# A change to a kernel

A Trainium2 kernel in Tile for eight cores. Each change is traced through the code before it is run; then its result is given, and at the end why.

## The inputs

From the reference program:

~~~python
D_MODEL = 2048
BATCH = 1
SEQ = 256
DEPTH = 2
CHUNK = 64
EPS = 1e-6
M_HEADS = 8
M_DV = D_MODEL // 2 // M_HEADS
M_DK = M_DV // 2
M_CONV = 4
G_HEADS = 4
G_DV = D_MODEL // 2 // G_HEADS
G_DK = G_DV // 2
G_RANK = 16
G_TAU = 16.0
S5_GROUP = 16
S5_GROUPS = D_MODEL // S5_GROUP
S5_STATE = 64
D_FF = ((8 * D_MODEL) // 3 + 127) // 128 * 128
FFN_CONV = 3
M_QK = M_HEADS * M_DK
M_V = M_HEADS * M_DV
G_QK = G_HEADS * G_DK
G_V = G_HEADS * G_DV
SPLITS = (M_QK, M_QK, M_V, M_V, M_HEADS, M_HEADS, G_QK, G_QK, G_V, G_V, G_RANK)
SPLIT_IDX = tuple(np.cumsum(SPLITS)[:-1].tolist())
IN_WIDTH = sum(SPLITS)
MIX_WIDTH = M_V + G_V
N_EVEN = (DEPTH + 1) // 2
N_ODD = DEPTH // 2
kernel_name = "hybrid_mlstm_gla_s5_streaming_encoder"
~~~

## The kernel

This version passes the check below. Parts that the changes do not touch are left out, as marked.

~~~python
import contextlib
import itertools
import math
import ml_dtypes
import numpy as np
from concourse import mybir
import concourse.bass as bass
ALL = ("core_a", "core_b", "hbm")
GROUPS = [list(range(8))]
BF = mybir.dt.bfloat16
F32 = mybir.dt.float32
ALU = mybir.AluOpType
ACT = mybir.ActivationFunctionType
EPS = 1e-6
FW = 688
TWO_PI = 2.0 * math.pi
MAGIC = 1.5 * 2.0 ** 23
SIN_SCALE = 6.283185
ALIAS = {"es1": "an", "es2": "an2", "fin0": "u0"}
LNEXP = "natural_log_exp_and_others"
SILU = "silu_and_others"
GELU = "gelu_apprx_tanh_and_others"
# ... lines 23 to 42 left out
    same = blk[:, None] == blk[None, :]
# ... lines 44 to 57 left out
OFFB = dict(ident=0, bd16=128, diag=256, inter=384)
OFF = dict(ident=0, neg=128, c64=256, tau=320)
NCONST = 325
def kernel(tc, ins, outs):
    nc = tc.nc
    x, out = ins["x"], outs[0]
    pid = nc.partition_id()
# ... lines 65 to 71 left out
    with es:
        wp = es.enter_context(tc.sbuf_pool(name="wp", bufs=1))
        sp = es.enter_context(tc.sbuf_pool(name="sp", bufs=1))
        tp = es.enter_context(tc.sbuf_pool(name="tp", bufs=3))
        pp = es.enter_context(tc.psum_pool(name="pp", bufs=1))
        class Ov:
            def __init__(self, pool):
                self.pool, self.pos, self.at = pool, {}, {}
            def __call__(self, chain, shape, dt, name):
                n = int(np.prod(shape[1:])) * (2 if dt == BF else 4)
                key = ALIAS.get(name, name)
                if key not in self.at:
                    self.at[key] = self.pos.get(chain, 0)
                    self.pos[chain] = self.at[key] + (n + 63) // 64 * 64
                return self.pool.tile(shape, dt, name=name, offset=self.at[key], tag="%s_%s" % (chain, name))
        ov1 = Ov(es.enter_context(tc.sbuf_pool(name="ov1", bufs=1)))
        ov2 = Ov(es.enter_context(tc.sbuf_pool(name="ov2", bufs=1)))
        def ps(shape, dt=F32, ring="b"):
            return pp.tile(shape, dt, name="p" + ring, tag="p" + ring, bufs=5 if ring == "a" else 3)
        V, S, G, T, Q = nc.vector, nc.scalar, nc.gpsimd, nc.tensor, nc.sync
        onesb = sp.tile([128, 128], BF, name="onesb")
        V.memset(onesb[:], 1.0)
        onesf = sp.tile([128, 128], F32, name="onesf")
# ... lines 95 to 98 left out
        cth = sp.tile([128, 512], BF, name="cth")
        S.dma_start(out=cth[:], in_=k_half[:, :])
        pr0 = sp.tile([16, 128], BF, name="pr0")
        S.dma_start(out=pr0[:], in_=ins["norm_mix"][0].rearrange("(a b) -> a b", b=128))
        ct = sp.tile([128, NCONST], F32, name="ct")
        S.dma_start(out=ct[:], in_=k_full[:, :])
        S.preload_act_table_set(LNEXP)
        def cst(n, w):
            return ct[:, OFF[n]:OFF[n] + w]
        def csth(n):
            return cth[:, OFFB[n]:OFFB[n] + 128]
        identb = csth("ident")
        Ez = sp.tile([128, 2, 4, 8, 2, 16], BF, name="Ez")
        Fz = sp.tile([128, 2, 5, 8, 2, 16], BF, name="Fz")
        G.memset(Ez[:], 0.0)
        G.memset(Fz[:], 0.0)
        lamr8 = sp.tile([8, 3, 128], BF, name="lamr8")
        ld8 = sp.tile([8, 2], BF, name="ld8")
        braw = ov2("P", [8, 2, 2048], BF, "braw")
        cl = ov2("P", [128, 2, 2, 64], BF, "cl")
        pr1 = sp.tile([128, 128], BF, name="pr1")
        pr = sp.tile([128, 128], BF, name="pr")
        pr2 = sp.tile([128, 128], BF, name="pr2")
# ... lines 122 to 124 left out
        G.dma_start(out=pr1[0:8, :], in_=ins["m_conv_w"][0].rearrange("k (h c) -> k h c", h=2)[:, :, bass.ds(pm * 128, 128)])
        G.dma_start(out=pr1[8:10, :], in_=ins["m_conv_b"][0].rearrange("(h c) -> h c", h=2)[:, bass.ds(pm * 128, 128)])
        bif = sp.tile([8, 2], BF, name="bif")
        G.dma_start(out=bif[:, 0:1], in_=ins["m_b_igate"].rearrange("o h -> h o"))
        G.dma_start(out=bif[:, 1:2], in_=ins["m_b_fgate"].rearrange("o h -> h o"))
        selm = ov1("M", [8, 256], F32, "selm")
        G.dma_start(out=selm[:], in_=k_selm[bass.ds(pm * 8, 8), :])
        gwg = sp.tile([16, 128], BF, name="gwg")
        G.dma_start(out=gwg[:], in_=ins["g_w_gate"][0, :, bass.ds(pm * 128, 128)])
        G.dma_start(out=pr1[14:15, :], in_=ins["g_b_gate"][:, bass.ds(pm * 128, 128)])
        G.dma_start(out=pr1[10:12, :], in_=ins["m_head_norm"][0, bass.ds(pm * 256, 256)].rearrange("(a b) -> a b", b=128))
        G.dma_start(out=pr1[12:14, :], in_=ins["g_head_norm"][0, bass.ds(pm * 256, 256)].rearrange("(a b) -> a b", b=128))
        G.dma_start(out=lamr8[:, 0, :], in_=ins["s5_lambda_re"][0].rearrange("(j h) n -> j (h n)", h=2))
        G.dma_start(out=lamr8[:, 1, :], in_=ins["s5_lambda_im"][0].rearrange("(j h) n -> j (h n)", h=2))
        G.dma_start(out=ld8[:], in_=ins["s5_log_dt"][0].rearrange("(j h) -> j h", h=2))
        G.dma_start(out=braw[:, 0], in_=ins["s5_b_re"][0].rearrange("(j h) n q -> j (h n q)", h=2))
        G.dma_start(out=braw[:, 1], in_=ins["s5_b_im"][0].rearrange("(j h) n q -> j (h n q)", h=2))
        G.dma_start(out=cl[:, 0], in_=ins["s5_c_re"][0].rearrange("(d g) p n -> (g p) d n", d=2))
        G.dma_start(out=cl[:, 1], in_=ins["s5_c_im"][0].rearrange("(d g) p n -> (g p) d n", d=2))
        wbig = wp.tile([128, 12288], BF, name="wbig")
        wqk = wbig[:, 0:4096].rearrange("p (k f) -> p k f", f=256)
        wvo = wbig[:, 4096:12288].rearrange("p (k f) -> p k f", f=512)
        wex = sp.tile([128, 16, 16], BF, name="wex")
        win = ins["w_in"]
        xown = ov1("M", [128, 2, 256], BF, "xown")
        KC = 4
# ... lines 151 to 160 left out
        wo = wp.tile([128, 16, 256], BF, name="wo", tag="wo")
        Q.dma_start(out=wo[:], in_=ins["w_out"][0].rearrange("(k p) f -> p k f", p=128))
        PN = dict(nf0=0, nf1=2, nm1=4, nfin=6, d=8, bglu=10)
        G.dma_start(out=pr[0:4, :], in_=ins["norm_ffn"].rearrange("l (a b) -> (l a) b", b=128))
        G.dma_start(out=pr[4:6, :], in_=ins["norm_mix"][1, bass.ds(pid * 256, 256)].rearrange("(a b) -> a b", b=128))
        G.dma_start(out=pr[6:8, :], in_=ins["norm_final"].rearrange("(a b) -> a b", b=128))
        G.dma_start(out=pr[8:10, :], in_=ins["s5_d"][0].rearrange("(a b) -> a b", b=128))
        G.dma_start(out=pr[10:12, :], in_=ins["s5_b_glu"][0].rearrange("(a b) -> a b", b=128))
        fwv = ins["ffn_conv_w"].rearrange("l k (h c) -> (l k) h c", h=2)
        fbv = ins["ffn_conv_b"].rearrange("l (h c) -> l h c", h=2)
        for hf in range(2):
            for (src, n, r0) in ((fwv, 6, hf * 40), (fbv, 2, hf * 40 + 30)):
                G.dma_start(out=pr2[r0:r0 + 5 * n, :], in_=src[:, hf, bass.ds(pid * FW, 640)].rearrange("l (a b) -> l a b", b=128))
                r1 = 80 if n == 6 else 86
                G.dma_start(out=pr2[r1:r1 + n, hf * 64:hf * 64 + 48], in_=src[:, hf, bass.ds(pid * FW + 640, 48)])
        def cpar(l, kk, kind, i, q=slice(0, 128)):
            if kind == 2:
                c = 80 + l * 3 + kk if kk < 3 else 86 + l
            else:
                c = kind * 40 + ((l * 3 + kk) * 5 if kk < 3 else 30 + l * 5) + i
            return pc2[q, c:c + 1]
        W0_ = ins["ffn_w_up"]
        wA = wp.tile([128, 16, 512], BF, name="wA")
        wB = wp.tile([128, 16, 512], BF, name="wB")
        wC = wp.tile([128, 16, 384], BF, name="wC")
        G.memset(wC[:, :, 176:192], 0.0)
        G.memset(wC[:, :, 240:256], 0.0)
        def load_up(l, which, part=slice(None)):
            pieces = {"A": ((wA, 0, 0, 256), (wA, 256, 5504, 256)),
                      "B": ((wB, 0, 256, 256), (wB, 256, 5760, 256)),
                      "C": ((wC, 0, 512, 176), (wC, 256, 5504 + 512, 128), (wC, 192, 5504 + 640, 48))}[which][part]
            for (dst, o, c, w) in pieces:
                Q.dma_start(out=dst[:, :, o:o + w], in_=W0_[l, :, bass.ds(pid * FW + c, w)].rearrange("(k p) f -> p k f", p=128))
        load_up(0, "A")
        load_up(0, "B", slice(0, 1))
        epst = sp.tile([128, 1], F32, name="epst")
        V.memset(epst[:], EPS)
        halfpi = sp.tile([128, 1], F32, name="halfpi")
        V.memset(halfpi[:], math.pi / 2)
        def columns(name, rows):
            c = sp.tile([128, 128], F32, name=name)
            t_ = ps([128, 128], BF)
            T.transpose(t_[:], rows[:], identb)
            V.tensor_copy(c[:], t_[:])
            return c
        pc1 = sp.tile([128, 128], F32, name="pc1")
        rs0 = sp.tile([128, 2], F32, name="rs0")
        ss0 = sp.tile([128, 2], F32, name="ss0")
        pc0 = sp.tile([128, 16], F32, name="pc0")
        mix = [sp.tile([128, 256], BF, name="mix%d" % j) for j in range(2)]
        h = [sp.tile([128, 256], F32, name="h%d" % j) for j in range(2)]
# ... lines 212 to 216 left out
        def P(n, i=0):
            if n in PN1:
                return pc1[:, PN1[n] + i:PN1[n] + i + 1]
            return pc[:, PN[n] + i:PN[n] + i + 1]
        def rstd_from(dst, src, n, p=128):
            S.activation(dst, src, ACT.Ln, bias=epst[0:p, :], scale=1.0 / n)
            S.activation(dst, dst, ACT.Exp, scale=-0.5)
        def pin(ins):
            tc.keep_in_program_order(ins)
# ... lines 226 to 251 left out
        def params():
            t_ = ps([128, 128], BF)
            T.transpose(t_[:], pr1[:], identb)
            V.tensor_copy(pc1[:], t_[:])
        clb = ov2("P", [128, 4, 2, 64], BF, "clb")
        def residual():
            V.tensor_copy(lamr8[:, 2, :].rearrange("p (h n) -> p h n", h=2), ld8[:].unsqueeze(2).broadcast_to([8, 2, 64]))
            V.tensor_copy(clb[:], cl[:].rearrange("p r d n -> p (r d) n").unsqueeze(2).broadcast_to([128, 4, 2, 64]))
            t_ = ps([128, 2, 256], BF)
            for j in range(2):
                for tt in range(2):
                    T.transpose(t_[:, j, tt * 128:(tt + 1) * 128], xown[:, tt, j * 128:(j + 1) * 128], identb)
            for j in range(2):
                S.copy(h[j][:], t_[:, j])
        def project(hook):
# ... lines 267 to 270 left out
            def qk_part(k):
                f = dict(start=(k == 0), stop=(k == 15))
                T.matmul(pq[:], lhsT=wqk[:, k, 0:128], rhs=uT[:, k], **f)
                T.matmul(pk[:], lhsT=wqk[:, k, 128:256], rhs=uT[:, k], **f)
            def vo_part(k):
                for tt in range(2):
                    T.matmul(pvo[tt][:], lhsT=uT[:, k, tt * 128:(tt + 1) * 128], rhs=wvo[:, k], start=(k == 0), stop=(k == 15))
            for c in range(4):
# ... lines 279 to 292 left out
                elif c == 3:
# ... lines 294 to 298 left out
                    hook("vo", res)
        def logsig(dst, z, t1, t2):
            V.scalar_tensor_tensor(t1, z, -1.0, z, op0=ALU.mult, op1=ALU.min)
            S.activation(t2, t1, ACT.Exp)
            S.activation(t2, t2, ACT.Ln, bias=1.0)
            V.scalar_tensor_tensor(dst, z, 0.0, t2, op0=ALU.min, op1=ALU.subtract)
        def table(name):
            tc.keep_in_program_order(S.preload_act_table_set(name))
        def finish(ytok, norm):
            t_ = ps([128, 2, 256], BF)
            for j in range(2):
                for tt in range(2):
                    T.transpose(t_[:, j, tt * 128:(tt + 1) * 128], ytok[:, tt, j * 128:(j + 1) * 128], identb)
            for j in range(2):
                lm = V.tensor_scalar(mix[j][:], t_[:, j], P(norm, j), None, op0=ALU.mult)
            with tc.issue_after(lm.ins):
                residual()
        mark = ov1.pos["M"]
        with tc.If(pid < 4) as cmp:
# ... lines 318 to 332 left out
            def hook(at, r):
# ... lines 334 to 350 left out
                elif at == "mid":
# ... lines 352 to 356 left out
                    for hd in range(2):
                        pA = ps([128, 256])
                        T.matmul(pA[:], lhsT=selm[:, hd * 128:(hd + 1) * 128], rhs=M, start=True, stop=True)
                        E = Em_[hd]
# ... lines 361 to 389 left out
            for hd in range(2):
# ... lines 391 to 394 left out
                W0 = tp.tile([128, 256], BF, name="W0", tag="tgs")
                W1 = tp.tile([128, 128], BF, name="W1", tag="tgy", bufs=2)
# ... lines 397 to 420 left out
        with cmp.Else():
# ... lines 422 to 429 left out
            CASES = ((0, 0), (0, 4), (1, 4))
            V.memset(Bz[:, 0:1], 0.0)
            V.memset(z[:, 3], 1.0)
            def hook2(at, r):
                if at == "ext":
# ... lines 435 to 451 left out
                    for n, (st, i0) in enumerate(CASES):
                        ar = tp.tile([128, 4, 128], F32, name="ar", bufs=2)
# ... lines 454 to 475 left out
            for n, (st, i0) in enumerate(CASES):
                kr = tp.tile([128, 4, 128], BF, name="kr", tag="ty")
# ... lines 478 to 481 left out
                W = tp.tile([128, 128], BF, name="W", tag="tgs")
                if i0 // 4 == st:
                    pD = ps([128, 128])
                    T.matmul(pD[:], lhsT=qq[:, 2, st * 128:st * 128 + 128], rhs=qq[:, 1, st * 128:st * 128 + 128], start=True, stop=True)
                    m2 = tp.tile([128, 128], F32, name="m2", tag="tvy", bufs=2)
# ... lines 487 to 506 left out
        def gather(pairs, stream):
            with tc.collective(replica_groups=GROUPS, shared_outs=[d for d, _, _ in pairs], sems=len(pairs), stream=stream) as cc:
                incs = [cc.remote_dma_broadcast_einops(d, s, remote_sem=sem, repeat=pat) for (d, s, pat), sem in zip(pairs, cc.sems)]
                last_sent[:] = [cc.last_trigger]
                for (d, _, _), sem, inc in zip(pairs, cc.sems, incs):
                    cc.wait_inc(sem, inc, acquire=[d])
        AG = "R p a -> S p R a"
        def alltoall(dst, src):
            with tc.collective(replica_groups=GROUPS, shared_outs=[dst[:]], sems=1, stream="m") as cc:
                (recv,) = cc.sems
                inc = cc.remote_dma_broadcast_einops(dst[:], src[:], remote_sem=recv, rearrange="R p S f -> S p R f")
                cc.wait_inc(recv, inc, acquire=[dst[:]])
        def squares(j):
            s_ = sp.tile([128, 256], BF, name="sqb%d" % j)
            S.activation(s_[:], h[j][:], ACT.Square)
            return s_
        def send_rows(sq):
            pr1_ = ps([1, 256])
            for j in range(2):
                T.matmul(pr1_[:], lhsT=onesb[:, 0:1], rhs=sq[j][:], start=(j == 0), stop=(j == 1))
            row = sp.tile([1, 256], F32, name="row_")
            V.tensor_copy(row[:], pr1_[:])
            rows_ = sp.tile([8, 256], F32, name="rows_")
            gather([(rows_[:], row[:], "R p a -> S (R p) a")], "r")
            return rows_
        def rstd_rows(rows_):
            pb = ps([128, 256])
            T.matmul(pb[:], lhsT=onesf[0:8, :], rhs=rows_[:], start=True, stop=True)
            rb = sp.tile([128, 256], F32, name="rb_")
            rstd_from(rb[:], pb[:], 2048.0)
            return rb
        wd = wbig[:].rearrange("p (k f) -> p k f", f=2048)
        ev = [sp.tile([128, 8, 256], BF, name="ev%d" % j) for j in range(2)]
        gather([(ev[j][:], mix[j][:], AG) for j in range(2)], "m")
        with tc.issue_after(last_sent[0].ins):
            G.memset(wd[:, 5], 0.0)
        pc = columns("pc", pr)
        pc2 = columns("pc2", pr2)
        t_ = ps([128, 35, 8], BF)
        for i in range(3):
            T.transpose(t_[:, i], lamr8[:, i], identb[0:8, 0:8])
        for ri in range(2):
            for q in range(16):
                T.transpose(t_[:, 3 + ri * 16 + q], braw[:, ri, q:2048:16], identb[0:8, 0:8])
        s5n = ov2("P", [128, 35, 8], F32, "s5n")
        V.tensor_copy(s5n[:], t_[:])
        tc_ = ps([128, 4, 128], BF)
        for i in range(4):
            T.transpose(tc_[:, i], clb[:, i].rearrange("p h n -> p (h n)"), identb)
        Cn = ov2("P", [128, 2, 8, 16], F32, "Cn")
        for hf in range(2):
# ... lines 558 to 562 left out
        mg = ov2("P", [128, 6, 8], F32, "mg")
# ... lines 564 to 567 left out
        xt = ov2("P", [128, 3, 8], F32, "xt")
        def fract(dst, src, k):
            V.tensor_scalar(k, src, MAGIC, None, op0=ALU.add)
            V.tensor_scalar(k, k, MAGIC, None, op0=ALU.subtract)
            V.tensor_tensor(dst, src, k, op=ALU.subtract)
# ... lines 573 to 576 left out
        an = ov2("P", [128, 552], F32, "an")
        an2 = ov2("P", [128, 552], F32, "an2")
        V.tensor_tensor(an[:, 0:40].rearrange("p (t j) -> p t j", j=8), xt[:, 0:1].broadcast_to([128, 5, 8]), tauc.unsqueeze(2).broadcast_to([128, 5, 8]), op=ALU.mult)
        V.tensor_tensor(an[:, 40:552].rearrange("p (j c) -> p j c", c=64), xt[:, 1].unsqueeze(2).broadcast_to([128, 8, 64]), cst("c64", 64).unsqueeze(1).broadcast_to([128, 8, 64]), op=ALU.mult)
        fract(an[:], an[:], an2[:])
        V.scalar_tensor_tensor(an2[:], an[:], -1.0, an[:], op0=ALU.mult, op1=ALU.max)
        tg = sp.tile([128, 2, 552], F32, name="tg")
        table(SILU)
        S.activation(tg[:, 1], an[:], ACT.Sin, scale=SIN_SCALE)
        S.activation(tg[:, 0], an2[:], ACT.Sin, scale=-SIN_SCALE, bias=halfpi[:])
        table(LNEXP)
        Pw = ov2("P", [128, 2, 5, 8], F32, "Pw")
        dec = sp.tile([128, 8, 64], F32, name="dec")
        cf = ov2("P", [128, 8, 8], F32, "cf")
        Bq = ov2("P", [128, 4, 16, 8], F32, "Bq")
        def powers_and_coefficients():
            for i in range(2):
                V.tensor_tensor(Pw[:, i].rearrange("p t j -> p (t j)"), tg[:, i, 0:40], mg[:, 0:5].rearrange("p t j -> p (t j)"), op=ALU.mult)
            V.tensor_copy(dec[:], mg[:, 5].unsqueeze(2).broadcast_to([128, 8, 64]))
            V.memset(dec[:, :, 0:1], 0.0)
            V.tensor_tensor(cf[:, 0:2], s5n[:, 0:2], s5n[:, 0:2], op=ALU.mult)
            V.tensor_tensor(cf[:, 0], cf[:, 0], cf[:, 1], op=ALU.add)
            V.reciprocal(cf[:, 0], cf[:, 0])
            V.tensor_scalar(cf[:, 1], Pw[:, 0, 1], -1.0, None, op0=ALU.add)
            V.tensor_tensor(cf[:, 2], cf[:, 1], s5n[:, 0], op=ALU.mult)
            V.tensor_tensor(cf[:, 3], Pw[:, 1, 1], s5n[:, 1], op=ALU.mult)
            V.tensor_tensor(cf[:, 4], Pw[:, 1, 1], s5n[:, 0], op=ALU.mult)
            V.tensor_tensor(cf[:, 5], cf[:, 1], s5n[:, 1], op=ALU.mult)
            V.tensor_tensor(cf[:, 2], cf[:, 2], cf[:, 3], op=ALU.add)
            V.tensor_tensor(cf[:, 3], cf[:, 4], cf[:, 5], op=ALU.subtract)
            V.tensor_tensor(cf[:, 2:4], cf[:, 2:4], cf[:, 0:1].broadcast_to([128, 2, 8]), op=ALU.mult)
            cr, ci = (cf[:, i:i + 1].broadcast_to([128, 16, 8]) for i in (2, 3))
            br, bi = s5n[:, 3:19], s5n[:, 19:35]
            V.tensor_tensor(Bq[:, 0], br, cr, op=ALU.mult)
            V.tensor_tensor(Bq[:, 1], bi, ci, op=ALU.mult)
            V.tensor_tensor(Bq[:, 2], br, ci, op=ALU.mult)
            V.tensor_tensor(Bq[:, 3], bi, cr, op=ALU.mult)
            V.tensor_tensor(Bq[:, 0], Bq[:, 0], Bq[:, 1], op=ALU.subtract)
            V.tensor_tensor(Bq[:, 1], Bq[:, 2], Bq[:, 3], op=ALU.add)
        es1 = ov2("P", [128, 4, 8, 16], F32, "es1")
        es2 = ov2("P", [128, 4, 8, 16], F32, "es2")
        fs1 = ov2("P", [128, 5, 8, 16], F32, "fs1")
        fs2 = ov2("P", [128, 5, 8, 16], F32, "fs2")
        be = [Bq[:, i].rearrange("p q j -> p j q").unsqueeze(1).broadcast_to([128, 4, 8, 16]) for i in range(2)]
        ce_ = [Cn[:, i].unsqueeze(1).broadcast_to([128, 5, 8, 16]) for i in range(2)]
        def e_steps():
            pb = [Pw[:, i, 0:4].unsqueeze(3).broadcast_to([128, 4, 8, 16]) for i in range(2)]
            for ri in range(2):
                yield lambda: V.tensor_tensor(es1[:], pb[0], be[ri], op=ALU.mult)
                yield lambda: V.tensor_tensor(es2[:], pb[1], be[1 - ri], op=ALU.mult)
                for hf in range(2):
                    q = slice(hf * 64, hf * 64 + 64)
                    yield lambda: V.tensor_tensor(Ez[q, ri, :, :, hf], es1[q], es2[q], op=(ALU.subtract, ALU.add)[ri])
        def f_part(eng, t):
            if True:
                n = t.stop - t.start
                pb = [Pw[:, i, t].unsqueeze(3).broadcast_to([128, n, 8, 16]) for i in range(2)]
                for ri in range(2):
# ... lines 635 to 638 left out
                    for hf in range(2):
# ... lines 640 to 642 left out
                        else:
                            eng.tensor_scalar(Fz[q, ri, t, :, hf], fs1[q, t], -1.0, None, op0=ALU.mult)
        last_scaled = []
        def send_scaled(j, norm):
            g = tp.tile([128, 256], BF, name="gh")
            last_scaled[:] = [V.tensor_scalar(g[:], h[j][:], P(norm, j), None, op0=ALU.mult)]
            u = ov1("L", [128, 8, 256], BF, "u%d" % j)
            gather([(u[:], g[:], AG)], "mn"[j])
            return u
        def warm(n):
            last = next(i for i in reversed(nc.cur_bb.bb.instructions) if i.engine == mybir.EngineType.PE)
            pw = ps([128, 512])
            with tc.issue_after(last):
                for _ in range(n):
                    T.matmul(pw[:], lhsT=identb, rhs=cth[:], start=True, stop=True)
        def contract(po, wt, c0, kk, act, first, last):
            for i, R in enumerate(range(8)):
                T.matmul(po[:], lhsT=wt[:, R * 2 + kk, c0:c0 + 128], rhs=act[:, R], start=(first and i == 0), stop=(last and i == 7))
        def gated(dst, src):
            return G.tensor_copy(dst, src)
        warm(3)
        gated(wB[0:1, 0, 256:257], ev[1][0:1, 0, 0:1])
        load_up(0, "B", slice(1, 2))
        po = [ps([128, 256], F32, "a") for _ in range(2)]
# ... lines 667 to 669 left out
        for j in range(2):
            contract(po[j], wo, j * 128, 1, ev[1], False, True)
            V.tensor_tensor(h[j][:], h[j][:], po[j][:], op=ALU.add)
            sq.append(squares(j))
            u.append(send_scaled(j, "nf0"))
        warm(12)
        wg = wp.tile([128, 16, 256], BF, name="wg", tag="wo")
        actt = ov1("L", [128, 6, 256], BF, "actt")
        V.memset(actt[:, 5], 0.0)
        UP = [(wA, 0, 0, 0), (wA, 256, 1, 0), (wA, 128, 0, 1), (wA, 384, 1, 1),
              (wB, 0, 0, 2), (wB, 256, 1, 2), (wB, 128, 0, 3), (wB, 384, 1, 3),
              (wC, 128, 2, 0), (wC, 0, 0, 4), (wC, 256, 1, 4)]
        NB = 5
        def load_down(l, gate):
            W = ins["ffn_w_down"]
            gt = gated(wd[0:1, 0, 0:1], gate)
            Q.dma_start(out=wd[:, 0:5], in_=W[l, 0:640].rearrange("(k p) f -> p k f", p=128))
            Q.dma_start(out=wd[0:48, 5], in_=W[l, 640:688])
            return gt
        Em = sp.tile([128, 2, 4, 2, 128], BF, name="Em")
        tapw = sp.tile([128, 2, 4, 128], BF, name="tapw")
        def operators():
            for ri in range(2):
                t_ = ps([128, 8, 128], BF)
                for ta in range(4):
                    for d in range(2):
                        T.transpose(t_[:, ta * 2 + d], Ez[:, ri, ta, d * 4:d * 4 + 4].rearrange("p j h q -> p (j h q)"), identb)
                S.copy(Em[:, ri].rearrange("p t d n -> p (t d) n"), t_[:])
        def tap_operators():
            for d in range(2):
                pt = ps([128, 4, 128])
                for ri in range(2):
                    T.matmul(pt[:], lhsT=Ez[:, ri, 0, d * 4:d * 4 + 4].rearrange("p j h q -> p (j h q)"),
                             rhs=Fz[:, ri, 0:4, d * 4:d * 4 + 4].rearrange("p t j h q -> p t (j h q)"), start=(ri == 0), stop=(ri == 1))
                V.tensor_tensor(tapw[:, d], pt[:], csth("bd16").unsqueeze(1).broadcast_to([128, 4, 128]), op=ALU.mult)
                V.scalar_tensor_tensor(tapw[:, d, 0], cst("ident", 128), P("d", d), tapw[:, d, 0], op0=ALU.mult, op1=ALU.add)
        def ffn(l, u, sq, after):
# ... lines 707 to 713 left out
            for i in range(NB):
                pu[i] = ps([128, 256], F32, "a")
                contract(pu[i], UP[i][0], UP[i][1], 0, u[0], True, False)
            rb = rstd_rows(rows_)
            table(SILU)
            for o in (0, 192, 256):
                gated(wC[0:1, 0, o:o + 1], u[1][0:1, 0, 0:1])
# ... lines 721 to 727 left out
            for i, (wt, c0, kind, n) in enumerate(UP):
# ... lines 729 to 732 left out
                a = tp.tile([128, 256], F32, name="a", tag="ta")
# ... lines 734 to 738 left out
                y = tp.tile([128, 256], F32, name="y", tag="ty")
                S.activation(y[:], a[:], ACT.Identity, bias=cpar(l, 3, kind, n), scale=cpar(l, 2, kind, n))
                V.scalar_tensor_tensor(y[:, 1:], a[:, 0:255], cpar(l, 1, kind, n), y[:, 1:], op0=ALU.mult, op1=ALU.add)
                def last(dst, q=slice(0, 128)):
                    V.scalar_tensor_tensor(dst[:, 2:], a[q, 0:254], cpar(l, 0, kind, n, q), y[q, 2:], op0=ALU.mult, op1=ALU.add)
                if kind == 2:
                    gy = tp.tile([128, 256], F32, name="gy", tag="tgy", bufs=2)
                    V.tensor_copy(gy[0:48, 0:2], y[0:48, 0:2])
                    last(gy[0:48], slice(0, 48))
                    vy = tp.tile([128, 256], F32, name="vy", tag="tvy", bufs=2)
# ... lines 749 to 752 left out
                elif kind == 0:
                    last(y)
                    gs = tp.tile([128, 256], F32, name="gs", tag="tgs")
# ... lines 756 to 764 left out
            def reduce_part(j):
                pf = ps([128, 256])
                for r in range(8):
                    T.matmul(pf[:], lhsT=identb, rhs=rcv[j][:, r], start=(r == 0), stop=(r == 7))
                V.tensor_tensor(h[j][:], h[j][:], pf[:], op=ALU.add)
                res.append(after(j))
            KO = (5, 0, 1, 2, 3, 4)
# ... lines 772 to 794 left out
        rows_ = send_rows(sq)
        tap_operators()
        rb = rstd_rows(rows_)
        table(GELU)
        for (t, o) in ((wg[0:1, 0, 0:1], 0), (wB[0:1, 0, 0:1], 0), (wB[0:1, 0, 256:257], 0)):
# ... lines 800 to 802 left out
        us = [sp.tile([128, 256], BF, name="us%d" % j) for j in range(2)]
        for j in range(2):
            V.scalar_tensor_tensor(us[j][:], h[j][:], P("nm1", j), rb[:], op0=ALU.mult, op1=ALU.mult)
        uv = [t[:].rearrange("p (c s) -> p c s", s=4) for t in us]
        pV = [ps([128, 2, 2, 64], F32, "a") for _ in range(4)]
        Vs = [ov2("W", [128, 2, 4, 64], F32, "Vs%d" % d) for d in range(2)]
        for d in range(2):
            for jj in range(4):
                q = slice(32 * jj, 32 * jj + 32)
                for ri in range(2):
                    for s in range(4):
                        T.matmul(pV[jj][:, d, ri], lhsT=Em[q, ri, 3 - s, d], rhs=uv[d][q, :, s],
                                 start=(s == 0), stop=(s == 3), tile_position=(32 * jj, 0))
                if jj % 2 == 0:
                    V.tensor_copy(Vs[d][:, :, jj], pV[jj][:, d])
                else:
                    S.copy(Vs[d][:, :, jj], pV[jj][:, d])
        yg = [sp.tile([128, 256], BF, name="yg%d" % d) for d in range(2)]
        for d in range(2):
            vr = [Vs[d][:, r].rearrange("p j c -> p (j c)") for r in range(2)]
            co = tg[:, 0, 40 + d * 256:40 + d * 256 + 256]
            si = tg[:, 1, 40 + d * 256:40 + d * 256 + 256]
            w = ov2("W", [128, 6, 256], F32, "w%d" % d)
            V.tensor_tensor(w[:, 0], vr[0], co, op=ALU.mult)
            G.tensor_tensor(w[:, 1], vr[1], si, op=ALU.mult)
            V.tensor_tensor(w[:, 2], vr[1], co, op=ALU.mult)
            V.tensor_tensor(w[:, 3], vr[0], si, op=ALU.mult)
            V.tensor_tensor(w[:, 2], w[:, 2], w[:, 3], op=ALU.subtract)
            V.tensor_tensor(w[:, 0], w[:, 0], w[:, 1], op=ALU.add)
            dc = dec[:, d * 4:d * 4 + 4].rearrange("p j c -> p (j c)")
            V.tensor_tensor_scan(w[:, 4], dc, w[:, 0], 0.0, op0=ALU.mult, op1=ALU.add)
            V.tensor_tensor_scan(w[:, 5], dc, w[:, 2], 0.0, op0=ALU.mult, op1=ALU.add)
            V.tensor_tensor(w[:, 0], w[:, 4], co, op=ALU.mult)
            G.tensor_tensor(w[:, 1], w[:, 5], si, op=ALU.mult)
            V.tensor_tensor(w[:, 2], w[:, 5], co, op=ALU.mult)
            xr = V.tensor_tensor(w[:, 3], w[:, 4], si, op=ALU.mult)
            Xs = ov2("W", [128, 2, 4, 64], BF, "Xs%d" % d)
            with tc.issue_after(xr.ins):
                V.memset(Xs[:, :, :, 0:1], 0.0)
            w8 = [w[:, i].rearrange("p (j c) -> p j c", j=4)[:, :, 0:63] for i in range(4)]
            V.tensor_tensor(Xs[:, 1, :, 1:64], w8[2], w8[3], op=ALU.add)
            V.tensor_tensor(Xs[:, 0, :, 1:64], w8[0], w8[1], op=ALU.subtract)
# ... lines 845 to 853 left out
            S.activation(yg[d][:], py[:].rearrange("p c s -> p (c s)"), ACT.Gelu_apprx_tanh)
            gather([(ev[d][:], yg[d][:], AG)], "mn"[d])
        warm(4)
        hb = sp.tile([128, 2], F32, name="hb")
        V.tensor_scalar(hb[:], pc[:, PN["bglu"]:PN["bglu"] + 2], 0.5, None, op0=ALU.mult)
        po = [ps([128, 256], F32, "a") for _ in range(2)]
# ... lines 860 to 862 left out
        for j in range(2):
            contract(po[j], wg, j * 128, 1, ev[1], False, True)
            th_ = tp.tile([128, 256], F32, name="th_", tag="ta")
            S.activation(th_[:], po[j][:], ACT.Tanh, bias=hb[:, j:j + 1], scale=0.5)
            V.tensor_scalar(th_[:], th_[:], 0.5, 0.5, op0=ALU.mult, op1=ALU.add)
            V.tensor_tensor(th_[:], th_[:], yg[j][:], op=ALU.mult)
            V.tensor_tensor(h[j][:], h[j][:], th_[:], op=ALU.add)
            u.append(send_scaled(j, "nf1"))
            sq.append(squares(j))
        warm(14)
        table(LNEXP)
        fin = [ov1("L", [128, 8, 2, 128], BF, "fin0"), ov1("L", [128, 8, 130], F32, "fin1")]
        def final_piece(j):
            s_ = squares(j)
            hf_ = tp.tile([128, 256], BF, name="hf_", tag="gh")
            V.tensor_scalar(hf_[:], h[j][:], P("nfin", j), None, op0=ALU.mult)
# ... lines 879 to 881 left out
            if j == 0:
                o_ = sp.tile([128, 256], BF, name="fo0")
# ... lines 884 to 886 left out
            o_ = sp.tile([128, 130], F32, name="fo1")
# ... lines 888 to 896 left out
        def fin_after(j):
            s_ = final_piece(j)
            sq0.append(s_)
            return s_
        ffn(1, u, sq, fin_after)
        ssf = sp.tile([128, 2], F32, name="ssf")
        V.tensor_reduce(ssf[:], fin[1][:, :, 128:130].rearrange("p r t -> p t r"), axis=mybir.AxisListType.X, op=ALU.add)
        rstd_from(ssf[:], ssf[:], 2048.0)
        of = ov1("L", [128, 2, 8, 2, 128], BF, "of")
# ... lines 906 to 911 left out
~~~

## The check

Each version is built for the chip and then run in the instruction-level simulator with its race detector on. The run must end, and the outputs must be finite and agree with the reference within bounds. A version can fail by a data race, a semaphore race, a deadlock, NaN or inf, wrong values, a read of memory that it has not written, or a refusal by the build. The simulator fills memory that was never written with NaN and refuses most reads of bytes that still belong to an earlier tile. Tile gives a tile its slot at its first write; tiles of one tag take their slots in the order in which the code first writes them, while other ready work may be reordered; a deadlock over slots is found when the kernel is built.

## Change 1, to the kernel above

~~~diff
--- before.py
+++ after.py
@@ -108,13 +108,9 @@
         def csth(n):
             return cth[:, OFFB[n]:OFFB[n] + 128]
         identb = csth("ident")
-        Ez = sp.tile([128, 2, 4, 8, 2, 16], BF, name="Ez")
-        Fz = sp.tile([128, 2, 5, 8, 2, 16], BF, name="Fz")
-        G.memset(Ez[:], 0.0)
-        G.memset(Fz[:], 0.0)
         lamr8 = sp.tile([8, 3, 128], BF, name="lamr8")
         ld8 = sp.tile([8, 2], BF, name="ld8")
-        braw = ov2("P", [8, 2, 2048], BF, "braw")
+        braw = ov2("P", [128, 2, 8, 16], BF, "braw")
         cl = ov2("P", [128, 2, 2, 64], BF, "cl")
         pr1 = sp.tile([128, 128], BF, name="pr1")
         pr = sp.tile([128, 128], BF, name="pr")
@@ -134,11 +130,24 @@
         G.dma_start(out=pr1[14:15, :], in_=ins["g_b_gate"][:, bass.ds(pm * 128, 128)])
         G.dma_start(out=pr1[10:12, :], in_=ins["m_head_norm"][0, bass.ds(pm * 256, 256)].rearrange("(a b) -> a b", b=128))
         G.dma_start(out=pr1[12:14, :], in_=ins["g_head_norm"][0, bass.ds(pm * 256, 256)].rearrange("(a b) -> a b", b=128))
+        PN = dict(nf0=0, nf1=2, nm1=4, nfin=6, d=8, bglu=10)
+        G.dma_start(out=pr[0:4, :], in_=ins["norm_ffn"].rearrange("l (a b) -> (l a) b", b=128))
+        G.dma_start(out=pr[4:6, :], in_=ins["norm_mix"][1, bass.ds(pid * 256, 256)].rearrange("(a b) -> a b", b=128))
+        G.dma_start(out=pr[6:8, :], in_=ins["norm_final"].rearrange("(a b) -> a b", b=128))
+        G.dma_start(out=pr[8:10, :], in_=ins["s5_d"][0].rearrange("(a b) -> a b", b=128))
+        G.dma_start(out=pr[10:12, :], in_=ins["s5_b_glu"][0].rearrange("(a b) -> a b", b=128))
+        fwv = ins["ffn_conv_w"].rearrange("l k (h c) -> (l k) h c", h=2)
+        fbv = ins["ffn_conv_b"].rearrange("l (h c) -> l h c", h=2)
+        for hf in range(2):
+            for (src, n, r0) in ((fwv, 6, hf * 40), (fbv, 2, hf * 40 + 30)):
+                G.dma_start(out=pr2[r0:r0 + 5 * n, :], in_=src[:, hf, bass.ds(pid * FW, 640)].rearrange("l (a b) -> l a b", b=128))
+                r1 = 80 if n == 6 else 86
+                G.dma_start(out=pr2[r1:r1 + n, hf * 64:hf * 64 + 48], in_=src[:, hf, bass.ds(pid * FW + 640, 48)])
         G.dma_start(out=lamr8[:, 0, :], in_=ins["s5_lambda_re"][0].rearrange("(j h) n -> j (h n)", h=2))
         G.dma_start(out=lamr8[:, 1, :], in_=ins["s5_lambda_im"][0].rearrange("(j h) n -> j (h n)", h=2))
         G.dma_start(out=ld8[:], in_=ins["s5_log_dt"][0].rearrange("(j h) -> j h", h=2))
-        G.dma_start(out=braw[:, 0], in_=ins["s5_b_re"][0].rearrange("(j h) n q -> j (h n q)", h=2))
-        G.dma_start(out=braw[:, 1], in_=ins["s5_b_im"][0].rearrange("(j h) n q -> j (h n q)", h=2))
+        G.dma_start(out=braw[:, 0], in_=ins["s5_b_re"][0].rearrange("(j h) n q -> (h n) j q", h=2))
+        G.dma_start(out=braw[:, 1], in_=ins["s5_b_im"][0].rearrange("(j h) n q -> (h n) j q", h=2))
         G.dma_start(out=cl[:, 0], in_=ins["s5_c_re"][0].rearrange("(d g) p n -> (g p) d n", d=2))
         G.dma_start(out=cl[:, 1], in_=ins["s5_c_im"][0].rearrange("(d g) p n -> (g p) d n", d=2))
         wbig = wp.tile([128, 12288], BF, name="wbig")
@@ -160,19 +169,6 @@
                 Q.dma_start(out=xown[:], in_=x[0, :, bass.ds(pid * 256, 256)].rearrange("(t p) d -> p t d", p=128))
         wo = wp.tile([128, 16, 256], BF, name="wo", tag="wo")
         Q.dma_start(out=wo[:], in_=ins["w_out"][0].rearrange("(k p) f -> p k f", p=128))
-        PN = dict(nf0=0, nf1=2, nm1=4, nfin=6, d=8, bglu=10)
-        G.dma_start(out=pr[0:4, :], in_=ins["norm_ffn"].rearrange("l (a b) -> (l a) b", b=128))
-        G.dma_start(out=pr[4:6, :], in_=ins["norm_mix"][1, bass.ds(pid * 256, 256)].rearrange("(a b) -> a b", b=128))
-        G.dma_start(out=pr[6:8, :], in_=ins["norm_final"].rearrange("(a b) -> a b", b=128))
-        G.dma_start(out=pr[8:10, :], in_=ins["s5_d"][0].rearrange("(a b) -> a b", b=128))
-        G.dma_start(out=pr[10:12, :], in_=ins["s5_b_glu"][0].rearrange("(a b) -> a b", b=128))
-        fwv = ins["ffn_conv_w"].rearrange("l k (h c) -> (l k) h c", h=2)
-        fbv = ins["ffn_conv_b"].rearrange("l (h c) -> l h c", h=2)
-        for hf in range(2):
-            for (src, n, r0) in ((fwv, 6, hf * 40), (fbv, 2, hf * 40 + 30)):
-                G.dma_start(out=pr2[r0:r0 + 5 * n, :], in_=src[:, hf, bass.ds(pid * FW, 640)].rearrange("l (a b) -> l a b", b=128))
-                r1 = 80 if n == 6 else 86
-                G.dma_start(out=pr2[r1:r1 + n, hf * 64:hf * 64 + 48], in_=src[:, hf, bass.ds(pid * FW + 640, 48)])
         def cpar(l, kk, kind, i, q=slice(0, 128)):
             if kind == 2:
                 c = 80 + l * 3 + kk if kk < 3 else 86 + l
@@ -193,6 +189,10 @@
                 Q.dma_start(out=dst[:, :, o:o + w], in_=W0_[l, :, bass.ds(pid * FW + c, w)].rearrange("(k p) f -> p k f", p=128))
         load_up(0, "A")
         load_up(0, "B", slice(0, 1))
+        Ez = sp.tile([128, 2, 4, 8, 2, 16], BF, name="Ez")
+        Fz = sp.tile([128, 2, 5, 8, 2, 16], BF, name="Fz")
+        G.memset(Ez[:], 0.0)
+        G.memset(Fz[:], 0.0)
         epst = sp.tile([128, 1], F32, name="epst")
         V.memset(epst[:], EPS)
         halfpi = sp.tile([128, 1], F32, name="halfpi")
@@ -525,13 +525,13 @@
             for j in range(2):
                 T.matmul(pr1_[:], lhsT=onesb[:, 0:1], rhs=sq[j][:], start=(j == 0), stop=(j == 1))
             row = sp.tile([1, 256], F32, name="row_")
-            V.tensor_copy(row[:], pr1_[:])
+            S.copy(row[:], pr1_[:])
             rows_ = sp.tile([8, 256], F32, name="rows_")
             gather([(rows_[:], row[:], "R p a -> S (R p) a")], "r")
             return rows_
         def rstd_rows(rows_):
             pb = ps([128, 256])
-            T.matmul(pb[:], lhsT=onesf[0:8, :], rhs=rows_[:], start=True, stop=True)
+            (T.matmul(pb[:], lhsT=onesf[0:8, :], rhs=rows_[:], start=True, stop=True))
             rb = sp.tile([128, 256], F32, name="rb_")
             rstd_from(rb[:], pb[:], 2048.0)
             return rb
@@ -542,13 +542,10 @@
             G.memset(wd[:, 5], 0.0)
         pc = columns("pc", pr)
         pc2 = columns("pc2", pr2)
-        t_ = ps([128, 35, 8], BF)
+        t_ = ps([128, 3, 8], BF)
         for i in range(3):
             T.transpose(t_[:, i], lamr8[:, i], identb[0:8, 0:8])
-        for ri in range(2):
-            for q in range(16):
-                T.transpose(t_[:, 3 + ri * 16 + q], braw[:, ri, q:2048:16], identb[0:8, 0:8])
-        s5n = ov2("P", [128, 35, 8], F32, "s5n")
+        s5n = ov2("P", [128, 3, 8], F32, "s5n")
         V.tensor_copy(s5n[:], t_[:])
         tc_ = ps([128, 4, 128], BF)
         for i in range(4):
@@ -580,18 +577,22 @@
         V.tensor_tensor(an[:, 40:552].rearrange("p (j c) -> p j c", c=64), xt[:, 1].unsqueeze(2).broadcast_to([128, 8, 64]), cst("c64", 64).unsqueeze(1).broadcast_to([128, 8, 64]), op=ALU.mult)
         fract(an[:], an[:], an2[:])
         V.scalar_tensor_tensor(an2[:], an[:], -1.0, an[:], op0=ALU.mult, op1=ALU.max)
-        tg = sp.tile([128, 2, 552], F32, name="tg")
+        tg = sp.tile([128, 2, 40], F32, name="tg")
+        trig = sp.tile([128, 3, 512], BF, name="trig")
         table(SILU)
-        S.activation(tg[:, 1], an[:], ACT.Sin, scale=SIN_SCALE)
-        S.activation(tg[:, 0], an2[:], ACT.Sin, scale=-SIN_SCALE, bias=halfpi[:])
+        S.activation(tg[:, 1], an[:, 0:40], ACT.Sin, scale=SIN_SCALE)
+        S.activation(tg[:, 0], an2[:, 0:40], ACT.Sin, scale=-SIN_SCALE, bias=halfpi[:])
+        S.activation(trig[:, 1], an[:, 40:552], ACT.Sin, scale=SIN_SCALE)
+        S.activation(trig[:, 2], an[:, 40:552], ACT.Sin, scale=-SIN_SCALE)
+        S.activation(trig[:, 0], an2[:, 40:552], ACT.Sin, scale=-SIN_SCALE, bias=halfpi[:])
         table(LNEXP)
         Pw = ov2("P", [128, 2, 5, 8], F32, "Pw")
         dec = sp.tile([128, 8, 64], F32, name="dec")
         cf = ov2("P", [128, 8, 8], F32, "cf")
-        Bq = ov2("P", [128, 4, 16, 8], F32, "Bq")
+        Bq = ov2("P", [128, 4, 8, 16], F32, "Bq")
         def powers_and_coefficients():
             for i in range(2):
-                V.tensor_tensor(Pw[:, i].rearrange("p t j -> p (t j)"), tg[:, i, 0:40], mg[:, 0:5].rearrange("p t j -> p (t j)"), op=ALU.mult)
+                V.tensor_tensor(Pw[:, i].rearrange("p t j -> p (t j)"), tg[:, i], mg[:, 0:5].rearrange("p t j -> p (t j)"), op=ALU.mult)
             V.tensor_copy(dec[:], mg[:, 5].unsqueeze(2).broadcast_to([128, 8, 64]))
             V.memset(dec[:, :, 0:1], 0.0)
             V.tensor_tensor(cf[:, 0:2], s5n[:, 0:2], s5n[:, 0:2], op=ALU.mult)
@@ -605,8 +606,8 @@
             V.tensor_tensor(cf[:, 2], cf[:, 2], cf[:, 3], op=ALU.add)
             V.tensor_tensor(cf[:, 3], cf[:, 4], cf[:, 5], op=ALU.subtract)
             V.tensor_tensor(cf[:, 2:4], cf[:, 2:4], cf[:, 0:1].broadcast_to([128, 2, 8]), op=ALU.mult)
-            cr, ci = (cf[:, i:i + 1].broadcast_to([128, 16, 8]) for i in (2, 3))
-            br, bi = s5n[:, 3:19], s5n[:, 19:35]
+            cr, ci = (cf[:, i].unsqueeze(2).broadcast_to([128, 8, 16]) for i in (2, 3))
+            br, bi = braw[:, 0], braw[:, 1]
             V.tensor_tensor(Bq[:, 0], br, cr, op=ALU.mult)
             V.tensor_tensor(Bq[:, 1], bi, ci, op=ALU.mult)
             V.tensor_tensor(Bq[:, 2], br, ci, op=ALU.mult)
@@ -617,7 +618,7 @@
         es2 = ov2("P", [128, 4, 8, 16], F32, "es2")
         fs1 = ov2("P", [128, 5, 8, 16], F32, "fs1")
         fs2 = ov2("P", [128, 5, 8, 16], F32, "fs2")
-        be = [Bq[:, i].rearrange("p q j -> p j q").unsqueeze(1).broadcast_to([128, 4, 8, 16]) for i in range(2)]
+        be = [Bq[:, i].unsqueeze(1).broadcast_to([128, 4, 8, 16]) for i in range(2)]
         ce_ = [Cn[:, i].unsqueeze(1).broadcast_to([128, 5, 8, 16]) for i in range(2)]
         def e_steps():
             pb = [Pw[:, i, 0:4].unsqueeze(3).broadcast_to([128, 4, 8, 16]) for i in range(2)]
@@ -643,9 +644,10 @@
                         else:
                             eng.tensor_scalar(Fz[q, ri, t, :, hf], fs1[q, t], -1.0, None, op0=ALU.mult)
         last_scaled = []
-        def send_scaled(j, norm):
-            g = tp.tile([128, 256], BF, name="gh")
-            last_scaled[:] = [V.tensor_scalar(g[:], h[j][:], P(norm, j), None, op0=ALU.mult)]
+        hn = [sp.tile([128, 256], F32, name="hn%d" % j) for j in range(2)]
+        def scaled_residual(j, norm):
+            S.activation(hn[j][:], h[j][:], ACT.Copy, scale=P(norm, j))
+        def send(j, g):
             u = ov1("L", [128, 8, 256], BF, "u%d" % j)
             gather([(u[:], g[:], AG)], "mn"[j])
             return u
@@ -657,10 +659,13 @@
                     T.matmul(pw[:], lhsT=identb, rhs=cth[:], start=True, stop=True)
         def contract(po, wt, c0, kk, act, first, last):
             for i, R in enumerate(range(8)):
-                T.matmul(po[:], lhsT=wt[:, R * 2 + kk, c0:c0 + 128], rhs=act[:, R], start=(first and i == 0), stop=(last and i == 7))
+                m = T.matmul(po[:], lhsT=wt[:, R * 2 + kk, c0:c0 + 128], rhs=act[:, R], start=(first and i == 0), stop=(last and i == 7))
+            return m
         def gated(dst, src):
             return G.tensor_copy(dst, src)
-        warm(3)
+        for j in range(2):
+            scaled_residual(j, "nf0")
+        warm(6)
         gated(wB[0:1, 0, 256:257], ev[1][0:1, 0, 0:1])
         load_up(0, "B", slice(1, 2))
         po = [ps([128, 256], F32, "a") for _ in range(2)]
@@ -669,10 +674,12 @@
         sq, u = [], []
         for j in range(2):
             contract(po[j], wo, j * 128, 1, ev[1], False, True)
-            V.tensor_tensor(h[j][:], h[j][:], po[j][:], op=ALU.add)
+            g = tp.tile([128, 256], BF, name="gh")
+            V.scalar_tensor_tensor(g[:], po[j][:], P("nf0", j), hn[j][:], op0=ALU.mult, op1=ALU.add)
+            u.append(send(j, g))
+            last_scaled[:] = [V.tensor_tensor(h[j][:], h[j][:], po[j][:], op=ALU.add)]
             sq.append(squares(j))
-            u.append(send_scaled(j, "nf0"))
-        warm(12)
+        warm(8)
         wg = wp.tile([128, 16, 256], BF, name="wg", tag="wo")
         actt = ov1("L", [128, 6, 256], BF, "actt")
         V.memset(actt[:, 5], 0.0)
@@ -713,8 +720,9 @@
             pu = {}
             for i in range(NB):
                 pu[i] = ps([128, 256], F32, "a")
-                contract(pu[i], UP[i][0], UP[i][1], 0, u[0], True, False)
-            rb = rstd_rows(rows_)
+                m = contract(pu[i], UP[i][0], UP[i][1], 0, u[0], True, False)
+            with tc.issue_after(m.ins):
+                rb = rstd_rows(rows_)
             table(SILU)
             for o in (0, 192, 256):
                 gated(wC[0:1, 0, o:o + 1], u[1][0:1, 0, 0:1])
@@ -795,7 +803,6 @@
         rows_ = send_rows(sq)
         tap_operators()
         rb = rstd_rows(rows_)
-        table(GELU)
         for (t, o) in ((wg[0:1, 0, 0:1], 0), (wB[0:1, 0, 0:1], 0), (wB[0:1, 0, 256:257], 0)):
             gated(t, rows_[0:1, 0:1])
         Q.dma_start(out=wg[:], in_=ins["s5_w_glu"][0].rearrange("(k p) f -> p k f", p=128))
@@ -804,44 +811,46 @@
         for j in range(2):
             V.scalar_tensor_tensor(us[j][:], h[j][:], P("nm1", j), rb[:], op0=ALU.mult, op1=ALU.mult)
         uv = [t[:].rearrange("p (c s) -> p c s", s=4) for t in us]
-        pV = [ps([128, 2, 2, 64], F32, "a") for _ in range(4)]
-        Vs = [ov2("W", [128, 2, 4, 64], F32, "Vs%d" % d) for d in range(2)]
+        pV = [ps([128, 2, 4, 64], F32, "a") for _ in range(2)]
+        Vs = [ov2("W", [128, 2, 256], BF, "Vs%d" % d) for d in range(2)]
         for d in range(2):
             for jj in range(4):
                 q = slice(32 * jj, 32 * jj + 32)
                 for ri in range(2):
                     for s in range(4):
-                        T.matmul(pV[jj][:, d, ri], lhsT=Em[q, ri, 3 - s, d], rhs=uv[d][q, :, s],
+                        T.matmul(pV[d][:, ri, jj], lhsT=Em[q, ri, 3 - s, d], rhs=uv[d][q, :, s],
                                  start=(s == 0), stop=(s == 3), tile_position=(32 * jj, 0))
-                if jj % 2 == 0:
-                    V.tensor_copy(Vs[d][:, :, jj], pV[jj][:, d])
+            for ri in range(2):
+                if d == ri == 0:
+                    V.tensor_copy(Vs[d][:, ri], pV[d][:, ri].rearrange("p j c -> p (j c)"))
                 else:
-                    S.copy(Vs[d][:, :, jj], pV[jj][:, d])
+                    S.copy(Vs[d][:, ri], pV[d][:, ri].rearrange("p j c -> p (j c)"))
+        table(GELU)
         yg = [sp.tile([128, 256], BF, name="yg%d" % d) for d in range(2)]
+        yh = [sp.tile([128, 2, 256], F32, name="yh%d" % d) for d in range(2)]
+        wa = [ov2("W", [128, 2, 256], BF, "wa%d" % d) for d in range(2)]
+        wb = [ov2("W", [128, 2, 256], BF, "wb%d" % d) for d in range(2)]
+        wy = [ov2("W", [128, 2, 256], BF, "wy%d" % d) for d in range(2)]
+        def cross(eng, d, src):
+            for r in range(2):
+                eng.tensor_tensor(wb[d][:, r], src[:, 1 - r], trig[:, 1 + r, d * 256:d * 256 + 256], op=ALU.mult)
+        cross(G, 1, Vs[1])
         for d in range(2):
-            vr = [Vs[d][:, r].rearrange("p j c -> p (j c)") for r in range(2)]
-            co = tg[:, 0, 40 + d * 256:40 + d * 256 + 256]
-            si = tg[:, 1, 40 + d * 256:40 + d * 256 + 256]
-            w = ov2("W", [128, 6, 256], F32, "w%d" % d)
-            V.tensor_tensor(w[:, 0], vr[0], co, op=ALU.mult)
-            G.tensor_tensor(w[:, 1], vr[1], si, op=ALU.mult)
-            V.tensor_tensor(w[:, 2], vr[1], co, op=ALU.mult)
-            V.tensor_tensor(w[:, 3], vr[0], si, op=ALU.mult)
-            V.tensor_tensor(w[:, 2], w[:, 2], w[:, 3], op=ALU.subtract)
-            V.tensor_tensor(w[:, 0], w[:, 0], w[:, 1], op=ALU.add)
+            co = trig[:, 0, d * 256:d * 256 + 256].unsqueeze(1).broadcast_to([128, 2, 256])
+            V.tensor_tensor(wa[d][:], Vs[d][:], co, op=ALU.mult)
+            if d == 0:
+                cross(V, d, Vs[d])
+            V.tensor_tensor(wa[d][:], wa[d][:], wb[d][:], op=ALU.add)
             dc = dec[:, d * 4:d * 4 + 4].rearrange("p j c -> p (j c)")
-            V.tensor_tensor_scan(w[:, 4], dc, w[:, 0], 0.0, op0=ALU.mult, op1=ALU.add)
-            V.tensor_tensor_scan(w[:, 5], dc, w[:, 2], 0.0, op0=ALU.mult, op1=ALU.add)
-            V.tensor_tensor(w[:, 0], w[:, 4], co, op=ALU.mult)
-            G.tensor_tensor(w[:, 1], w[:, 5], si, op=ALU.mult)
-            V.tensor_tensor(w[:, 2], w[:, 5], co, op=ALU.mult)
-            xr = V.tensor_tensor(w[:, 3], w[:, 4], si, op=ALU.mult)
+            for r in range(2):
+                V.tensor_tensor_scan(wy[d][:, r], dc, wa[d][:, r], 0.0, op0=ALU.mult, op1=ALU.add)
+            V.tensor_tensor(wa[d][:], wy[d][:], co, op=ALU.mult)
+            cross(V, d, wy[d])
             Xs = ov2("W", [128, 2, 4, 64], BF, "Xs%d" % d)
+            w8 = [w[d][:].rearrange("p r (j c) -> p r j c", j=4)[:, :, :, 0:63] for w in (wa, wb)]
+            xr = V.tensor_tensor(Xs[:, :, :, 1:64], w8[0], w8[1], op=ALU.subtract)
             with tc.issue_after(xr.ins):
                 V.memset(Xs[:, :, :, 0:1], 0.0)
-            w8 = [w[:, i].rearrange("p (j c) -> p j c", j=4)[:, :, 0:63] for i in range(4)]
-            V.tensor_tensor(Xs[:, 1, :, 1:64], w8[2], w8[3], op=ALU.add)
-            V.tensor_tensor(Xs[:, 0, :, 1:64], w8[0], w8[1], op=ALU.subtract)
             py = ps([128, 64, 4])
             for ta in range(4):
                 T.matmul(py[:, :, ta:4], lhsT=tapw[:, d, ta], rhs=uv[d][:, :, 0:4 - ta], start=(ta == 0), stop=False, skip_group_check=True)
@@ -853,7 +862,11 @@
                                  stop=(jj == 3 and ta == 3 and ri == 1), skip_group_check=True, tile_position=(0, 32 * jj))
             S.activation(yg[d][:], py[:].rearrange("p c s -> p (c s)"), ACT.Gelu_apprx_tanh)
             gather([(ev[d][:], yg[d][:], AG)], "mn"[d])
-        warm(4)
+            if d == 0:
+                warm(5)
+            G.tensor_scalar(yh[d][:, 0], yg[d][:], 0.5, None, op0=ALU.mult)
+            G.tensor_scalar(yh[d][:, 1], yg[d][:], P("nf1", d), 0.5, op0=ALU.mult, op1=ALU.mult)
+            scaled_residual(d, "nf1")
         hb = sp.tile([128, 2], F32, name="hb")
         V.tensor_scalar(hb[:], pc[:, PN["bglu"]:PN["bglu"] + 2], 0.5, None, op0=ALU.mult)
         po = [ps([128, 256], F32, "a") for _ in range(2)]
@@ -864,10 +877,12 @@
             contract(po[j], wg, j * 128, 1, ev[1], False, True)
             th_ = tp.tile([128, 256], F32, name="th_", tag="ta")
             S.activation(th_[:], po[j][:], ACT.Tanh, bias=hb[:, j:j + 1], scale=0.5)
-            V.tensor_scalar(th_[:], th_[:], 0.5, 0.5, op0=ALU.mult, op1=ALU.add)
-            V.tensor_tensor(th_[:], th_[:], yg[j][:], op=ALU.mult)
-            V.tensor_tensor(h[j][:], h[j][:], th_[:], op=ALU.add)
-            u.append(send_scaled(j, "nf1"))
+            g = tp.tile([128, 256], BF, name="gh")
+            V.scalar_tensor_tensor(yh[j][:, 1], th_[:], 1.0, yh[j][:, 1], op0=ALU.add, op1=ALU.mult)
+            V.tensor_tensor(g[:], hn[j][:], yh[j][:, 1], op=ALU.add)
+            u.append(send(j, g))
+            V.scalar_tensor_tensor(yh[j][:, 0], th_[:], 1.0, yh[j][:, 0], op0=ALU.add, op1=ALU.mult)
+            V.tensor_tensor(h[j][:], h[j][:], yh[j][:, 0], op=ALU.add)
             sq.append(squares(j))
         warm(14)
         table(LNEXP)
~~~

### Trace

1. Hunks in order.
   - Ez/Fz allocation and memsets move below `load_up(0, "B", slice(0, 1))`. `braw` becomes [128, 2, 8, 16].
   - The pr/pr2 loads move above the lamr8 loads. The braw loads take a "(h n) j q" source view.
   - `send_rows` copies its PSUM row with `S.copy`. `rstd_rows` gains parentheses only.
   - The s5n transposes shrink to [128, 3, 8], and the 32 braw transposes go.
   - `tg` becomes [128, 2, 40]. New BF tile `trig` [128, 3, 512] with a negated sine. `Bq`, `cr`, `ci`, `br`, `bi`, `be` are re-laid out.
   - `send_scaled` splits into `scaled_residual` (new `hn`) and `send`. `contract` returns its last matmul. Warm counts change.
   - The first contraction now sends g before updating h. ffn puts `rstd_rows` under `issue_after(m.ins)`.
   - `table(GELU)` moves. `pV` goes from four "a" tiles indexed by jj to two indexed by d. `Vs` becomes BF. New `wa`, `wb`, `wy`, `yh`. The S5 arithmetic and the gate update are rewritten.

2. Moved loads. Are pr, pr2, Ez and Fz written before their readers? pr and pr2 are read by `columns("pc", pr)` and `columns("pc2", pr2)`, far below both positions. Ez and Fz are first used by e_steps, f_part and `operators`, all defined after the new memsets. `fwv` and `fbv` depend on `ins`, and the moved loads on `ins` and `pid`, both available earlier. Closed.

3. braw layout. In the source (j h) n q, strides are j 2048, h 1024, n 16, q 1. Since 64·16 = 1024, (h n) is one step of 16 with count 128, giving [128, 8, 16], equal to `braw[:, 0]`. The old route gave B[j,h,n,q] on partition h·64+n at `s5n[:, 3+ri*16+q, j]`; the new address is `braw[p, ri, j, q]` with the same p. `cr` is [128,8] extended to [128,8,16], and `be` is [128,4,8,16] in t, j, q order, as es1 expects. Values are unchanged, and mixed BF/F32 inputs are converted on read.

4. Overlay bytes in ov2. From the printed calls, chain P is: braw 0, cl 512, clb 1024, s5n 2048, Cn 2176, mg 3200, xt 3392, an 3520, an2 5760, Pw 8000, cf 8320, Bq 8576, fs1 10624, fs2 13184, ending at 15744 (unless a left-out line adds a tile). es1 and es2 need 2048 bytes inside the 2240-byte slots of an and an2. Chain W is Vs0 0, Vs1 1024, wa 2048 and 3072, wb 4096 and 5120, wy 6144 and 7168, Xs 8192 and 9216, ending at 10240. W tiles do not overlap each other. P's printed readers precede W in the code; calls inside ffn are left out. Space: P shrinks by 8704, while sp changes by 3072 − 4096 + 2048 + 4096 = +5120. The total falls.

5. Sine tables. `trig` indices 0, 1, 2 hold cos, sin, −sin. `cross` with r=0 writes src[1]·sin, and with r=1 writes −src[0]·sin. Forward sum: v0·cos + v1·sin and v1·cos − v0·sin, as before. After the scan, `wa − wb` gives y0·cos − y1·sin and y1·cos + y0·sin, the old Xs[0] and Xs[1]. The signs agree. Vs, trig and the scan outputs are now rounded to bf16. The scan writes a BF output; whether a builder check objects is not shown, and the Trainium skill does not say. This leaves a small residual risk.

6. Gate update. With th = tanh(x/2), sigmoid is (th+1)/2. `yh[:,0]` = 0.5·yg gives the h increment; `yh[:,1]` = 0.5·nf1·yg, and hn = nf1·h, so g = nf1·(h + sigmoid·yg). hn is taken from h after ffn(0) and before the update, by tile-tracked order. In the first contraction g = nf0·po + hn with one PSUM tensor input, legal for VectorE. G's `yh` operations use SBUF only. `ACT.Copy` with a [128,1] scale is an ordinary ScalarE operand form.

7. `last_scaled`. It is no longer refreshed for ffn(1); its use is in left-out lines of ffn. If it feeds an `issue_after`, the edge is to an older instruction and merely looser. `rstd_rows` after m: m waits on u[0], `pu` holds five "a" slots, and `pb` uses ring "b". No printed line makes m wait on `pb`, so no cycle is seen.

8. Activation tables. `rstd_rows` (Ln, Exp) precedes the moved `table(GELU)`, the `S.copy` calls are plain copies, and Gelu and Tanh follow it. The order is sound.

9. pV banks. The new tile `ps([128, 2, 4, 64], F32, "a")` takes 2·4·64·4 = 2048 bytes per partition, exactly one bank. Before, `pV[jj][:, d, ri]` gave each jj its own tile, hence its own bank. Now the write is `pV[d][:, ri, jj]` with `tile_position=(32 * jj, 0)`, operands `Em[q, ri, 3 - s, d]` and `uv[d][q, :, s]`, q = 32·jj to 32·jj+32.
   - d=0, jj=0: eight matmuls on row tile 0 write columns 0–63 (ri=0) and 256–319 (ri=1) of the bank, on all 128 partitions.
   - d=0, jj=1: eight on row tile 32 write columns 64–127 and 320–383 of the same bank.
   - d=0, jj=3: row tile 96, columns 192–255 and 448–511, same bank.
   - d=1 repeats this in the second bank.

   Do disjoint columns save it? The Trainium skill's PSUM page states that different row tiles cannot access one bank at the same time, that software must synchronise them, and that two TensorE writes from different row tiles of one tiling mode into one bank × quadrant raise the collision at four or more columns per matmul. Here each writes 64 columns in all four quadrants.

10. Does anything order jj=0's last matmul (ri=1, s=3) against jj=1's first (ri=0, s=0)? Both are on T. Their inputs Em and us[0] are complete before either, so no semaphore lies between them. The copy `V.tensor_copy(Vs[d][:, ri], ...)` comes only after all four jj. Tile gives two TensorE instructions in one bank queue order only, which does not cover different row tiles. The Trainium skill's TensorE page describes matmuls of distinct row groups as running concurrently, about 4 ns apart, though starting and ending in program order. So the two writes overlap in one bank with nothing separating them. The transition occurs three times per d.

11. Could the accumulation flags also go wrong? Each group's four matmuls are consecutive in the code, and a later `start` clears bits only of groups whose matmuls were issued earlier. In program order the sums would be right. The trouble is simultaneous bank access. By contrast, the later `tile_position=(0, 32 * jj)` writes are column tiles on disjoint partitions, which may share a bank.

12. Weighing. Layouts, trigonometry, gate algebra and overlay space all close on printed lines. The bf16 scan output is a minor doubt for a build refusal or for accuracy. The strongest fault is structural: four row tiles now write one PSUM bank with no wait between them, at the first S5 contraction on every schedule that keeps the code's order. The forecast is a PSUM bank conflict reported by the race detector; a pass would need the detector to treat TensorE's queue order as sufficient across row tiles.

Verdict before the run: it fails with a data race (chance of passing: 27 in 100).

### Result

The version failed with a data race.

~~~text
concourse.bass_interp.WorkerRaceCondition: Worker process crashed during simulation: 1 (exit code 1), 2 (exit code 1), 3 (exit code 1), 5 (exit code 1), 7 (exit code 1), 8 (exit code 1)
Worker 1 raised bass_rust.PsumBankConflict: PSUM bank conflict (core 0): PE WRITE(pa_1569) and the earlier PE WRITE(pa_1569) both use PSUM bank 6, partitions 0-31, and nothing orders them: the earlier instruction is PE instruction #1079 and engine PE is only synchronized with PE instructions through #1063. PSUM collision: two Tensor Engine matmuls from different row tiles (stationary operands at SBUF partitions 0 and 32, tiling mode 32x128) write the same PSUM bank quadrant (partitions 0-127 and 0-127) without ordering. The PE array runs different row tiles of one tiling mode concurrently; on  [cut]
Prior Instruction I-1580 :  PE Matmult out=[dt.float32@pa_1569_set+256:[[512, 128], [1, 64]]] in=[dt.bfloat16@us0_1565_set+3:[[256, 32], [4, 64]], dt.bfloat16@Em_988_set+1024:[[2048, 32], [1, 128]]] start_tensor_calc=False stop_tensor_calc=True tile_size=(32, 128) tile_position=(0, 0) ldweights=False  layer=timed_kernel
Current Instruction I-1581 :  PE Matmult out=[dt.float32@pa_1569_set+64:[[512, 128], [1, 64]]] in=[dt.bfloat16@us0_1565_set+8192:[[256, 32], [4, 64]], dt.bfloat16@Em_988_set+66304:[[2048, 32], [1, 128]]] start_tensor_calc=True stop_tensor_calc=False tile_size=(32, 128) tile_position=(32, 0) ldweights=False  layer=timed_kernel
Prior Instruction Traceback:
File "kernel.py", line 821, in kernel
T.matmul(pV[d][:, ri, jj], lhsT=Em[q, ri, 3 - s, d], rhs=uv[d][q, :, s],
Current Instruction Traceback:
File "kernel.py", line 821, in kernel_
~~~

## Trying a fix

Steps 9 and 10 found this fault: I-1580 writes pa_1569 from row tile 0 and I-1581 from row tile 32, both in bank 6, which is one `pV[d]`. Each row tile needs its own bank, so `pV` is indexed by `jj` again and the copies follow.

~~~diff
--- before.py
+++ after.py
@@ -812,5 +812,5 @@
             V.scalar_tensor_tensor(us[j][:], h[j][:], P("nm1", j), rb[:], op0=ALU.mult, op1=ALU.mult)
         uv = [t[:].rearrange("p (c s) -> p c s", s=4) for t in us]
-        pV = [ps([128, 2, 4, 64], F32, "a") for _ in range(2)]
+        pV = [ps([128, 2, 2, 64], F32, "a") for _ in range(4)]
         Vs = [ov2("W", [128, 2, 256], BF, "Vs%d" % d) for d in range(2)]
         for d in range(2):
@@ -819,11 +819,10 @@
                 for ri in range(2):
                     for s in range(4):
-                        T.matmul(pV[d][:, ri, jj], lhsT=Em[q, ri, 3 - s, d], rhs=uv[d][q, :, s],
+                        T.matmul(pV[jj][:, d, ri], lhsT=Em[q, ri, 3 - s, d], rhs=uv[d][q, :, s],
                                  start=(s == 0), stop=(s == 3), tile_position=(32 * jj, 0))
-            for ri in range(2):
-                if d == ri == 0:
-                    V.tensor_copy(Vs[d][:, ri], pV[d][:, ri].rearrange("p j c -> p (j c)"))
+                if jj % 2 == 0:
+                    V.tensor_copy(Vs[d][:, :, jj * 64:jj * 64 + 64], pV[jj][:, d])
                 else:
-                    S.copy(Vs[d][:, ri], pV[d][:, ri].rearrange("p j c -> p (j c)"))
+                    S.copy(Vs[d][:, :, jj * 64:jj * 64 + 64], pV[jj][:, d])
         table(GELU)
         yg = [sp.tile([128, 256], BF, name="yg%d" % d) for d in range(2)]
~~~

Four live tiles of ring "a" take four of its five banks, one per row tile, as before the change. Each copy moves [128, 2, 64] into its 64 columns of the BF `Vs[d]`, and the eight copies fill both tiles. Copies and matmuls of one bank are ordered by Tile. The risk left is a fault later in the rewritten S5 or gate arithmetic, such as bf16 rounding out of bounds, which the stopped run never reached. Chance of passing: 85 in 100.

The patched version passed the check.

The run confirms that one bank per row tile closes the conflict and that the rewritten S5 and gate code behind it meets the bounds; the patched version was not run on a chip. The patch cures the fault. It gives up one full bank per `d` and one copy per `d` and `ri`: eight smaller copies replace four, and VectorE takes four of them instead of one. No run tested that split alone.

## Why change 1 failed

The rule that decides the case is in the message and on the Trainium skill's PSUM page alike: different row tiles of one tiling mode must not write one bank quadrant without ordering. Queue order for two TensorE instructions does not cover it. Before the change `pV[jj][:, d, ri]` protected these lines, with one tile and so one bank per row tile.

The fault is one of the chip as well: that page measured error 1004 at four or more fp32 columns per matmul, and these write 64. This kernel on a chip: not run.

The trace in hindsight. The forecast was right, and steps 9 and 10 decided it: they found the pair of row tiles that the run then printed. The recounts hold: 2048 bytes per tile, 64 columns per matmul, three transitions per `d`, and on the printed calls chain P ending at 15744 and W at 10240. Step 5's doubt about the bf16 scan output is settled for the check, since the patched version keeps `wy` in BF and passes. Step 7 rested on left-out lines of ffn for the use of `last_scaled`, and step 4 on left-out lines for other P tiles and readers; the patched version keeps both as the change left them.

To carry over. When a change regroups PSUM tiles for matmuls with differing row `tile_position`, check that no two row tiles of one tiling mode write one bank quadrant without a wait or an explicit drain between them; disjoint columns and queue order do not protect them.
